# Renaming the scratch lists of precomputed squares and one readiness helper in the row-norm prologue of the hybrid encoder kernel

A Trainium2 kernel in raw Bass, reviewed for correctness before it was run.

## The reference

~~~python
import functools
import jax, jax.numpy as jnp
from jax import lax
import numpy as np
D_MODEL = 2048
BATCH = 1
SEQ = 512
DEPTH = 1
DEC_BATCH = 1
DEC_SEQ = 32
PAST_LEN = 128
CHUNK = 64
LEFT_CHUNKS = 8
WINDOW = LEFT_CHUNKS * CHUNK
BAND = (LEFT_CHUNKS + 1) * CHUNK
HEAD_DIM = 128
D_A = D_MODEL // 2
N_HEADS_A = D_A // HEAD_DIM
D_M = D_MODEL // 4
N_HEADS_M = D_M // HEAD_DIM
N_MEM = 256
D_RNN = D_MODEL // 4
N_RNN_BLOCKS = 8
RNN_BLOCK = D_RNN // N_RNN_BLOCKS
CONV_B = 4
LRU_C = 8.0
D_FF = 3 * D_MODEL
CONV_F = 3
REL_CLIP = 256
EPS = 1e-6
D_MIX = D_A + D_M + D_RNN
D_IN = 3 * D_A + D_M + 2 * D_RNN
SPLITS = (D_A, 2 * D_A, 3 * D_A, 3 * D_A + D_M, 3 * D_A + D_M + D_RNN)
NEG = -1e30
kernel_name = 'hybrid_stream_chunk_encoder'
def rmsnorm(x, g):
    xf = x.astype(jnp.float32)
    y = xf * lax.rsqrt(jnp.mean(xf * xf, axis=-1, keepdims=True) + EPS)
    return (y * g.astype(jnp.float32)).astype(x.dtype)
def causal_dwconv(x, past, w, b):
    width = w.shape[0]
    t = x.shape[1]
    xp = jnp.concatenate([past, x], axis=1)
    y = b
    for k in range(width):
        y = y + w[k] * xp[:, k:k + t]
    return y, xp[:, -(width - 1):]
def softmax_attend(q, k, v, bias):
    s = jnp.einsum('...qhd,...khd->...hqk', q, k).astype(jnp.float32) * (HEAD_DIM ** -0.5) + bias
    p = jax.nn.softmax(s, axis=-1)
    return jnp.einsum('...hqk,...khd->...qhd', p.astype(v.dtype), v)
def rel_bias(table, dist):
    idx = jnp.clip(dist, -REL_CLIP, REL_CLIP) + REL_CLIP
    return jnp.take(table, idx, axis=1).astype(jnp.float32)
def band_attention_prompt(q, k, v, rel_table):
    b, s, h, dh = q.shape
    nc = s // CHUNK
    pad = ((0, 0), (WINDOW, 0), (0, 0), (0, 0))
    kp = jnp.pad(k, pad)
    vp = jnp.pad(v, pad)
    idx = jnp.arange(nc)[:, None] * CHUNK + jnp.arange(BAND)[None, :]
    kb = kp[:, idx]
    vb = vp[:, idx]
    qb = q.reshape(b, nc, CHUNK, h, dh)
    dist = jnp.arange(CHUNK)[:, None] + WINDOW - jnp.arange(BAND)[None, :]
    valid = jnp.where(idx >= WINDOW, 0.0, NEG).astype(jnp.float32)
    bias = rel_bias(rel_table, dist)[None] + valid[:, None, None, :]
    out = softmax_attend(qb, kb, vb, bias[None])
    return out.reshape(b, s, h, dh)
def band_attention_sample(q, k, v, k_past, v_past, rel_table):
    p_len = k_past.shape[1]
    t = q.shape[1]
    kk = jnp.concatenate([k_past, k], axis=1)
    vv = jnp.concatenate([v_past, v], axis=1)
    dist = (p_len + jnp.arange(t))[:, None] - jnp.arange(p_len + t)[None, :]
    return softmax_attend(q, kk, vv, rel_bias(rel_table, dist)[None])
def memory_kv(mem, g_mem, w_mem_kv, g_k_m):
    b, n, _ = mem.shape
    k, v = jnp.split(rmsnorm(mem, g_mem) @ w_mem_kv, 2, axis=-1)
    k = rmsnorm(k.reshape(b, n, N_HEADS_M, HEAD_DIM), g_k_m)
    return k, v.reshape(b, n, N_HEADS_M, HEAD_DIM)
def _lin_combine(left, right):
    a1, b1 = left
    a2, b2 = right
    return a1 * a2, a2 * b1 + b2
def rg_lru(x, h0, w_a, b_a, w_i, b_i, lam):
    b, t, _ = x.shape
    xb = x.reshape(b, t, N_RNN_BLOCKS, RNN_BLOCK)
    def gate(w, bias):
        z = jnp.einsum('btni,nij->btnj', xb, w).reshape(b, t, D_RNN) + bias
        return jax.nn.sigmoid(z.astype(jnp.float32))
    r = gate(w_a, b_a)
    i = gate(w_i, b_i)
    log_a = -LRU_C * r * jax.nn.softplus(-lam.astype(jnp.float32))
    a = jnp.exp(log_a)
    u = jnp.sqrt(-jnp.expm1(2.0 * log_a)) * (i * x.astype(jnp.float32))
    a_cum, b_cum = lax.associative_scan(_lin_combine, (a, u), axis=1)
    h = a_cum * h0.astype(jnp.float32)[:, None] + b_cum
    return h.astype(x.dtype), h[:, -1].astype(x.dtype)
def trunk_layer(x, attn_a, mem_k, mem_v, b_conv_past, b_h0, f_conv_past,
                g_attn, w_in, g_q_a, g_k_a, g_q_m, conv_b_w, conv_b_b,
                w_rg_a, b_rg_a, w_rg_i, b_rg_i, lru_lambda, w_out,
                g_ffn, w_up, conv_f_w, conv_f_b, w_down):
    b, t, _ = x.shape
    z = rmsnorm(x, g_attn) @ w_in
    q_a, k_a, v_a, q_m, x_b, g_b = jnp.split(z, SPLITS, axis=-1)
    q_a = rmsnorm(q_a.reshape(b, t, N_HEADS_A, HEAD_DIM), g_q_a)
    k_a = rmsnorm(k_a.reshape(b, t, N_HEADS_A, HEAD_DIM), g_k_a)
    v_a = v_a.reshape(b, t, N_HEADS_A, HEAD_DIM)
    o_a = attn_a(q_a, k_a, v_a).reshape(b, t, D_A)
    q_m = rmsnorm(q_m.reshape(b, t, N_HEADS_M, HEAD_DIM), g_q_m)
    o_m = softmax_attend(q_m, mem_k, mem_v, 0.0).reshape(b, t, D_M)
    xc, b_conv_new = causal_dwconv(x_b, b_conv_past, conv_b_w, conv_b_b)
    h, b_h_new = rg_lru(xc, b_h0, w_rg_a, b_rg_a, w_rg_i, b_rg_i, lru_lambda)
    o_b = h * jax.nn.gelu(g_b)
    x = x + jnp.concatenate([o_a, o_m, o_b], axis=-1) @ w_out
    up = rmsnorm(x, g_ffn) @ w_up
    up, f_conv_new = causal_dwconv(up, f_conv_past, conv_f_w, conv_f_b)
    val, gt = jnp.split(up, 2, axis=-1)
    x = x + (jax.nn.gelu(gt) * val) @ w_down
    return x, k_a, v_a, b_conv_new, b_h_new, f_conv_new
def setup_inputs(seed: int = 0) -> dict:
    key = jax.random.key(seed)
    keys = jax.random.split(key, 40)
    counter = [0]
    f32 = jnp.float32
    def nk():
        k = keys[counter[0]]
        counter[0] += 1
        return k
    def nrm(shape, scale=1.0):
        return jax.random.normal(nk(), shape, f32) * scale
    def gain(shape):
        return 1.0 + 0.1 * nrm(shape)
    L = DEPTH
    a_rows = min(WINDOW, PAST_LEN)
    inputs = {
        'x_prompt': nrm((BATCH, SEQ, D_MODEL)),
        'x_sample': nrm((DEC_BATCH, DEC_SEQ, D_MODEL)),
        'cache_a_k': nrm((L, DEC_BATCH, a_rows, N_HEADS_A, HEAD_DIM)),
        'cache_a_v': nrm((L, DEC_BATCH, a_rows, N_HEADS_A, HEAD_DIM)),
        'cache_mem_k': nrm((L, DEC_BATCH, N_MEM, N_HEADS_M, HEAD_DIM)),
        'cache_mem_v': nrm((L, DEC_BATCH, N_MEM, N_HEADS_M, HEAD_DIM)),
        'cache_b_conv': nrm((L, DEC_BATCH, CONV_B - 1, D_RNN)),
        'state_b_h': nrm((L, DEC_BATCH, D_RNN), 0.5),
        'cache_f_conv': nrm((L, DEC_BATCH, CONV_F - 1, 2 * D_FF)),
        'mem_prompt': nrm((BATCH, N_MEM, D_MODEL)),
        'g_attn': gain((L, D_MODEL)),
        'w_in': nrm((L, D_MODEL, D_IN), D_MODEL ** -0.5),
        'g_q_a': gain((L, HEAD_DIM)),
        'g_k_a': gain((L, HEAD_DIM)),
        'rel_table': nrm((L, N_HEADS_A, 2 * REL_CLIP + 1), 0.3),
        'g_q_m': gain((L, HEAD_DIM)),
        'g_k_m': gain((L, HEAD_DIM)),
        'g_mem': gain((L, D_MODEL)),
        'w_mem_kv': nrm((L, D_MODEL, 2 * D_M), D_MODEL ** -0.5),
        'conv_b_w': nrm((L, CONV_B, D_RNN), CONV_B ** -0.5),
        'conv_b_b': nrm((L, D_RNN), 0.02),
        'w_rg_a': nrm((L, N_RNN_BLOCKS, RNN_BLOCK, RNN_BLOCK), RNN_BLOCK ** -0.5),
        'b_rg_a': nrm((L, D_RNN), 0.02),
        'w_rg_i': nrm((L, N_RNN_BLOCKS, RNN_BLOCK, RNN_BLOCK), RNN_BLOCK ** -0.5),
        'b_rg_i': nrm((L, D_RNN), 0.02),
    }
    a0 = jax.random.uniform(nk(), (L, D_RNN), f32, 0.9, 0.999)
    s = a0 ** (1.0 / LRU_C)
    inputs['lru_lambda'] = jnp.log(s) - jnp.log1p(-s)
    inputs['w_out'] = nrm((L, D_MIX, D_MODEL), D_MIX ** -0.5)
    inputs['g_ffn'] = gain((L, D_MODEL))
    inputs['w_up'] = nrm((L, D_MODEL, 2 * D_FF), D_MODEL ** -0.5)
    inputs['conv_f_w'] = nrm((L, CONV_F, 2 * D_FF), CONV_F ** -0.5)
    inputs['conv_f_b'] = nrm((L, 2 * D_FF), 0.02)
    inputs['w_down'] = nrm((L, D_FF, D_MODEL), D_FF ** -0.5)
    return inputs
def reference(x_prompt, x_sample, cache_a_k, cache_a_v, cache_mem_k, cache_mem_v,
              cache_b_conv, state_b_h, cache_f_conv, mem_prompt,
              g_attn, w_in, g_q_a, g_k_a, rel_table, g_q_m, g_k_m, g_mem, w_mem_kv,
              conv_b_w, conv_b_b, w_rg_a, b_rg_a, w_rg_i, b_rg_i, lru_lambda,
              w_out, g_ffn, w_up, conv_f_w, conv_f_b, w_down):
    xp, xs = x_prompt, x_sample
    bp, sp, _ = xp.shape
    keep = min(WINDOW, sp)
    ak_p, av_p, mk_p, mv_p, bc_p, bh_p, fc_p = [], [], [], [], [], [], []
    ak_s, av_s, bc_s, bh_s, fc_s = [], [], [], [], []
    for l in range(DEPTH):
        shared = (g_attn[l], w_in[l], g_q_a[l], g_k_a[l], g_q_m[l], conv_b_w[l], conv_b_b[l],
                  w_rg_a[l], b_rg_a[l], w_rg_i[l], b_rg_i[l], lru_lambda[l], w_out[l],
                  g_ffn[l], w_up[l], conv_f_w[l], conv_f_b[l], w_down[l])
        mem_k, mem_v = memory_kv(mem_prompt, g_mem[l], w_mem_kv[l], g_k_m[l])
        xp, k_a, v_a, bc, bh, fc = trunk_layer(
            xp, functools.partial(band_attention_prompt, rel_table=rel_table[l]),
            mem_k, mem_v,
            jnp.zeros((bp, CONV_B - 1, D_RNN), xp.dtype),
            jnp.zeros((bp, D_RNN), xp.dtype),
            jnp.zeros((bp, CONV_F - 1, 2 * D_FF), xp.dtype),
            *shared)
        ak_p.append(k_a[:, sp - keep:])
        av_p.append(v_a[:, sp - keep:])
        mk_p.append(mem_k)
        mv_p.append(mem_v)
        bc_p.append(bc)
        bh_p.append(bh)
        fc_p.append(fc)
        xs, k_a, v_a, bc, bh, fc = trunk_layer(
            xs, functools.partial(band_attention_sample, k_past=cache_a_k[l],
                                  v_past=cache_a_v[l], rel_table=rel_table[l]),
            cache_mem_k[l], cache_mem_v[l], cache_b_conv[l], state_b_h[l], cache_f_conv[l],
            *shared)
        ak_s.append(k_a)
        av_s.append(v_a)
        bc_s.append(bc)
        bh_s.append(bh)
        fc_s.append(fc)
    return (xp, xs,
            jnp.stack(ak_p), jnp.stack(av_p), jnp.stack(mk_p), jnp.stack(mv_p),
            jnp.stack(bc_p), jnp.stack(bh_p), jnp.stack(fc_p),
            jnp.stack(ak_s), jnp.stack(av_s), jnp.stack(bc_s), jnp.stack(bh_s), jnp.stack(fc_s))
_drawn_inputs = setup_inputs
def setup_inputs(seed=0):
    import zlib
    import numpy as np
    out = dict(_drawn_inputs(seed))
    spreads = {}
    factors = {'g_q_a': 5.729, 'g_q_m': 8.0, 'b_rg_a': 8.0, 'b_rg_i': 8.0, 'conv_f_b': 3.698}
    for name, (base, spread) in spreads.items():
        noise = np.random.default_rng([zlib.crc32(name.encode()), seed]).standard_normal(out[name].shape)
        drawn = base * np.exp(spread * noise) if base else spread * noise
        out[name] = __import__('jax').numpy.asarray(drawn.astype(out[name].dtype))
    for name, factor in factors.items():
        out[name] = (out[name] * factor).astype(out[name].dtype)
    return out
~~~

## The kernel before

This version passed the check below.

Parts that the change does not touch are left out, as marked.

~~~python
from contextlib import ExitStack
import concourse.bass as bass
from concourse import mybir
ALU = mybir.AluOpType
ACT = mybir.ActivationFunctionType
F32 = mybir.dt.float32
F32R = mybir.dt.float32r
P = 128
D = 2048
KT = D // P
SEQ, DEC = 512, 32
ROWS = SEQ + DEC
HALF = ROWS // 2
BODY = SEQ - HALF
N_MEM = 256
HA, HM = 8, 4
D_A, D_M, D_RNN = HA * P, HM * P, 512
RT = D_RNN // P
PAST = 128
D_FF = 6144
FT = D_FF // P
CB, CF = 4, 3
GROUP = 4
NG = FT // GROUP
EPS = 1e-6
MASKED = -1e30
CHUNK = 64
REL = 256
Q_TILES = SEQ // P
TILES = Q_TILES + 1
EXT = 640
PER_H = 3
U_MEM = 0
U_QX = U_MEM + 2 * HM
U_HEAD = U_QX + 2 * HM
U_GB = U_HEAD + 3 * HA
U_OUT = U_GB + RT
U_FF = U_OUT + KT
UP, DOWN = 2 * GROUP, KT * GROUP // 16
FF_PER = UP + DOWN
U_LOOP = U_FF + UP
DOWN_TILES = 16 // GROUP
FF_TILES = UP + KT
U_LAST = U_LOOP + FF_PER * (NG - 1)
PAR = {}
_n = 0
for _name, _w in (("g_attn", KT), ("g_mem", KT), ("g_ffn", KT), ("g_q_a", 1), ("g_k_a", 1),
                  ("g_q_m", 1), ("g_k_m", 1), ("conv_b_w", CB * RT), ("conv_b_b", RT),
                  ("b_rg_a", RT), ("b_rg_i", RT), ("lam", RT), ("h0", RT),
# ... lines 50 to 53 left out
N_PAR = _n
N_MEMROWS = 0
N_MEMK = 1
N_XROWS = N_MEMK + HM
N_QM = N_XROWS + 1
N_HEAD = N_QM + HM
N_X1ROWS = N_HEAD + 2 * HA
W_MEMV = 0
W_M = W_MEMV + HM
PER_M = TILES + 2
W_A = W_M + PER_M * HM
PER_A = 2 + TILES + 2
# ... lines 66 to 78 left out
def encoder(nc, xT, memT, cache_kT, cache_v, cache_mkT, cache_mv, params, rel_table, w_in,
            w_mem_kv, w_rg_a, w_rg_i, w_out, w_up, w_down,
            yT, kT_out, vT_out, mkT_out, mvT_out, b_conv_out, b_h_out, f_conv_out):
    with ExitStack() as ctx:
        def sb(name, shape, dt=F32):
            return ctx.enter_context(nc.sbuf_tensor(name, shape, dt))
        def sem(name):
            return ctx.enter_context(nc.semaphore(name))
        up_w = ROWS + 2 * (CF - 1)
        UP_W = up_w + DEC
        rows = sb("rows", [P, KT, ROWS])
        xh = sb("xh", [P, KT, ROWS], F32R)
        xl = sb("xl", [P, KT, ROWS], F32R)
# ... lines 92 to 109 left out
        ident = place(at, "ident", [P, P])
        mean_head = place(at, "mean_head", [P, P])
        z = place(at, "z", [P, 2, HALF])
        sq = place(at, "sq", [P, 2, HALF])
        sd = place(at, "sd", [P, 2, HALF])
        vT = place(at, "vT", [P, ROWS])
        memk = place(at, "memk", [P, HM, N_MEM])
        memv = place(at, "memv", [P, HM, 2, P])
        qT = place(at, "qT", [P, ROWS])
        kT = place(at, "kT", [P, ROWS])
        v_rows = place(at, "v_rows", [P, TILES, P])
        prob = [place(at, f"prob{t}", [P, max(t + 1, 2) * P]) for t in range(Q_TILES)]
        prob.append(place(at, "prob_s", [P, N_MEM]))
        probT = place(at, "probT", [P, 10 * P + 2 * DEC])
        bias = place(at, "bias", [P, 2, SEQ])
        past = place(at, "past", [P, 2, 4, P])
        rg = place(at, "rg", [P, 2, RT, P])
        xb = place(at, "xb", [P, ROWS + 2 * (CB - 1)])
        scale_q = place(at, "scale_q", [P, 2])
        lam = place(at, "lam", [P, 7, RT])
        row_max = place(at, "row_max", [P, TILES])
        row_neg = place(at, "row_neg", [P, TILES])
        row_sum = place(at, "row_sum", [P, TILES])
        row_inv = place(at, "row_inv", [P, TILES])
        b_last = place(at, "b_last", [P, RT, 2 * (CB - 1)])
        h_last = place(at, "h_last", [P, RT, 2])
        assert overlay + at[0] <= nc.sbuf_top, (at, nc.sbuf_top - overlay)
        at_ff = [0]
        hh = place(at_ff, "hh", [P, GROUP, ROWS], F32R)
        hl = place(at_ff, "hl", [P, GROUP, ROWS], F32R)
        upb = [place(at_ff, f"up{n}", [P, UP_W]) for n in range(2)]
        cv = [place(at_ff, f"conv{n}", [P, ROWS + CF - 1]) for n in range(2)]
        sd1 = place(at_ff, "sd1", [P, 2, HALF])
        sum1 = place(at_ff, "sum1", [P, ROWS])
        sq1 = place(at_ff, "sq1", [P, ROWS])
        assert overlay + at_ff[0] <= nc.sbuf_top, (at_ff, nc.sbuf_top - overlay)
        xc, ga, gi, dec, tan = (rows[:, n, :] for n in range(5))
        q_m = [rows[:, 5, :], rows[:, 6, :]]
        sum0, sq0 = qT[:, :], kT[:, :]
        early = [t[:, c, 0:N_MEM] for t in (z, sq, sd) for c in range(2)]
        early += [vT[:, 0:N_MEM], vT[:, N_MEM:2 * N_MEM]]
        early_x = [bias[:].rearrange("p c n -> p (c n)"), past[:].rearrange("p a c n -> p (a c n)"),
                   v_rows[:].rearrange("p t n -> p (t n)"), xb[:, CB - 1:]]
        early_x = [t[:, 0:ROWS] for t in early_x]
        spread, table = probT[0:HA, 0:EXT], probT[0:HA, EXT:EXT + 2 * REL + 1]
        slots = [ctx.enter_context(nc.psum_tensor(f"out{n}", [P, 2, 512], F32)) for n in range(4)]
        scores, flip = slots[2][:, 0, :], slots[2][:, 1, :]
        means = slots[3]
        ext_dram = nc.dram_tensor("bias_by_distance", [HA, EXT], F32, kind="Internal")
        skew_dram = nc.dram_tensor("bias_skewed", [HA, P, SEQ], F32, kind="Internal")
        raw_loaded = [sem("raw_loaded0"), sem("raw_loaded1")]
        hi_split = sem("hi_split")
        lo_split = sem("lo_split")
        tile_ready = sem("tile_ready")
        tile_read = sem("tile_read")
        xhi = sem("xhi")
        xlo = sem("xlo")
        rows_used = sem("rows_used")
        params_in = sem("params_in")
        conv_f_in = sem("conv_f_in")
        mem_in = [sem(f"mem_in{n}") for n in range(4)]
        x_in = [sem(f"x_in{n}") for n in range(4)]
        x_again = [sem(f"x_again{n}") for n in range(4)]
        table_in = sem("table_in")
        spread_ready = sem("spread_ready")
        ext_stored = sem("ext_stored")
        skew_stored = sem("skew_stored")
        bias_in = [sem("bias_in0"), sem("bias_in1")]
        bias_masked = sem("bias_masked")
        past_in = [sem("past_in0"), sem("past_in1")]
        rg_zeroed = sem("rg_zeroed")
        gates_in = sem("gates_in")
        consts = sem("consts")
        set_apart = sem("set_apart")
        pool_step = sem("pool_step")
        dve_step = sem("dve_step")
        act_step = sem("act_step")
        row_squares = sem("row_squares")
        sums_ready = sem("sums_ready")
        prepared = sem("prepared")
        lam_ready = sem("lam_ready")
        lam_exp = sem("lam_exp")
        squares = sem("squares")
# ... lines 193 to 245 left out
        def mem_vT(n):
            return vT[:, n % 2 * N_MEM:(n % 2 + 1) * N_MEM]
        def mem_steps(u):
            return {3: [("k", 0)], 4: [("k", 1)], 5: [("k", 2)], 6: [("k", 3), ("v", 0)],
# ... lines 250 to 276 left out
        def _(sp):
# ... lines 278 to 288 left out
            def load_past(a, keys, values):
                n = keys.shape[1] // P
                sp.dma_start(past[:, a % 2, 0:n, :].rearrange("p c n -> p (c n)"),
                             keys).then_inc(past_in[a % 2], 16)
                sp.dma_start(past[:, a % 2, 2:2 + n, :], values).then_inc(past_in[a % 2], 16)
            def m_past(m):
                if m == 0:
# ... lines 296 to 300 left out
            def head_loads(h, hr, flips=0, logits=0):
# ... lines 302 to 305 left out
                apart(sp, logits)
                sp.dma_start(bias[:, h % 2, :], skew_dram.ap()[hr] if isinstance(hr, int) else
                             skew_dram.ap()[bass.ds(hr, 1)].rearrange("o p n -> (o p) n")
                             ).then_inc(bias_in[h % 2], 16)
# ... lines 310 to 323 left out
            def store_v(h, hr, more=0):
                sp.wait_ge(tile_read, U_HEAD + PER_H * (h + 1) + PER_H * more)
                apart(sp, more)
                store(vT_out, hr, vT[:, :], v_out)
            n_early = PAR["conv_f_w"]
            sp.dma_start(par[:, 0:n_early], params[:, 0:n_early]).then_inc(params_in, 16)
            load(0, mem_w(0))
            for n in range(4):
                sp.dma_start(rows[:, 4 * n:4 * n + 4, 0:N_MEM],
                             k_major(memT)[:, 4 * n:4 * n + 4, :]).then_inc(mem_in[n], 16)
            load(1, mem_w(1))
# ... lines 335 to 343 left out
            for n in range(4):
                sp.dma_start(rows[:, 4 * n:4 * n + 4, :],
                             k_major(xT)[:, 4 * n:4 * n + 4, :]).then_inc(x_in[n], 16)
                if n < 3:
                    load(5 + n, mem_w(5 + n))
            load(U_QX, in_w(3 * D_A))
            sp.wait_ge(rg_zeroed, 1)
            for g, w in enumerate((w_rg_a, w_rg_i)):
                for b in range(2):
                    half = slice(CHUNK * b, CHUNK * (b + 1))
# ... lines 354 to 362 left out
            for n in range(3):
                store_mem_k(n)
            load(U_QX + 1, in_w(3 * D_A + D_M))
            store_mem_k(3)
            for n in range(HM):
# ... lines 368 to 371 left out
            for m in range(1, HM):
                for n in range(2):
                    load(U_QX + 2 * m + n, in_w(3 * D_A + n * D_M + m * P))
                if m >= 1:
                    m_past(m - 1)
# ... lines 377 to 414 left out
            for n in range(4):
                sp.dma_start(rows[:, 4 * n:4 * n + 4, :],
                             k_major(xT)[:, 4 * n:4 * n + 4, :]).then_inc(x_again[n], 16)
            with sp.Fori(0, 3) as i:
# ... lines 419 to 443 left out
            for a, b in zip(ends, ends[1:]):
                sp.wait_ge(tile_read, tiles_through(U_LAST - 1) + b)
                sp.dma_start(k_major(yT)[:, a:b, :], rows[:, a:b, :]).then_inc(y_out, 16)
            sp.wait_ge(mk_out, 16 * HM)
            for n in range(2):
                sp.wait_ge(mv_out[n], 16 * 2)
            sp.wait_ge(k_out, 16 * HA)
            sp.wait_ge(v_out, 16 * HA)
            sp.wait_ge(small_out, 16 * 3)
            sp.wait_ge(y_out, 16 * (len(ends) - 1))
        @block.gpsimd
        def _(pool):
            chain = Chain(pool, pool_step)
            nc.gpsimd.memset(mean_rows[:], 1.0 / D).then_inc(consts, 1)
            nc.gpsimd.memset(mean_head[:], 1.0 / P).then_inc(consts, 1)
            nc.gpsimd.memset(eps[:], EPS).then_inc(consts, 1)
            nc.gpsimd.memset(zero[:], 0.0).then_inc(consts, 1)
            chain.link(nc.gpsimd.memset(ident[:], 0.0))
            nc.gpsimd.affine_select(out=ident[:], in_=ident[:], compare_op=ALU.not_equal, fill=1.0,
                                    base=0, pattern=[[-1, P]], channel_multiplier=1
                                    ).then_inc(consts, 1)
            nc.gpsimd.memset(rg[:], 0.0).then_inc(rg_zeroed, 1)
            nc.gpsimd.memset(xb[:, 0:CB - 1], 0.0).then_inc(consts, 1)
            def sum_squares(total, square, width, ready, squared=[]):
                for k in range(KT):
                    ready(k)
                    tile = rows[:, k, 0:width]
                    if k == 0:
                        chain.link(nc.gpsimd.tensor_tensor(total[:, 0:width], tile, tile, ALU.mult))
                        continue
                    if k < KT - len(squared):
                        term = square[:, 0:width]
                        chain.link(nc.gpsimd.tensor_tensor(term, tile, tile, ALU.mult))
                    else:
                        term = squared[k - KT]
                    add = nc.gpsimd.tensor_tensor(total[:, 0:width], total[:, 0:width], term, ALU.add)
                    if k < KT - 1:
                        chain.link(add)
                add.then_inc(sums_ready, 1)
            def mem_ready(k):
                if k < KT - len(early):
                    pool.wait_ge(mem_in[k // 4], 16)
                else:
                    pool.wait_ge(row_squares, k - (KT - len(early)) + 1)
            sum_squares(sum0, sq0, N_MEM, mem_ready, early)
            pool.wait_ge(sums_ready, 1)
            pool.wait_ge(means_ready, N_MEMROWS + 1)
            def x_ready(k):
                if k < KT - len(early_x):
                    pool.wait_ge(x_in[k // 4], 16)
                else:
                    pool.wait_ge(row_squares, len(early) + k - (KT - len(early_x)) + 1)
            sum_squares(sum0, sq0, ROWS, x_ready, early_x)
            def mask(h, i=0):
                pool.wait_ge(bias_in[h % 2], 16 * (h // 2 + 1) + 16 * i)
                apart(pool, i)
                nc.gpsimd.memset(bias[0:CHUNK, h % 2, SEQ - CHUNK:SEQ], MASKED).then_inc(bias_masked, 1)
            mask(0)
            with pool.Fori(0, 3) as i:
                mask(1, i)
                mask(2, i)
            mask(HA - 1)
            pool.wait_ge(flip_read, flips_before(HM + HA))
            pool.wait_ge(mixed, RT)
            pool.wait_ge(k_out, 16 * HA)
            pool.wait_ge(v_out, 16 * HA)
            pool.wait_ge(xlo, 4 * KT)
            sum_squares(sum1, sq1, ROWS, lambda k: pool.wait_ge(tile_read, U_OUT + k + 1))
            for n in range(2):
                nc.gpsimd.memset(upb[n][:, 0:CF - 1], 0.0).then_inc(edges, 1)
        @block.scalar
        def _(act):
            def hi(u, more=0, tiles=0):
                if u:
                    act.wait_ge(hi_split, u + more)
                act.wait_ge(raw_loaded[u % 2], 16 * (u // 2 + 1) + 8 * more)
                if u >= 2:
                    act.wait_ge(tile_ready, tiles_through(u - 2) + tiles)
                nc.scalar.copy(wh[:, u % 2, :], raw[:, u % 2, :]).then_inc(hi_split, 1)
            def split_rows(gain, first, end, ready, at=11, between=None, tiles=range(KT)):
                for k in tiles:
                    ready(k)
                    src, dst = rows[:, k, first:end], xh[:, k, first:end]
                    if gain is None:
                        nc.scalar.copy(dst, src).then_inc(xhi, 1)
                    else:
                        nc.scalar.mul(dst, src, col(gain, k)).then_inc(xhi, 1)
                    if between and k == at:
                        between()
            def square(n, u, more=0, tiles=0, width=ROWS):
                act.wait_ge(tile_read, u + 1 + tiles)
                act.wait_ge(means_ready, n + more)
                src, dst = (z[:], sq[:]) if width == ROWS else (z[:, 0, 0:width], sq[:, 0, 0:width])
                nc.scalar.activation(dst, src, ACT.Square).then_inc(squares, 1)
            def root(n, more=0, width=ROWS, out=sd):
                act.wait_ge(means_ready, n + 1 + more)
                if n > 0:
# ... lines 541 to 543 left out
                else:
                    dst, src = out[:, 0, 0:width], means[:, 0, 0:width]
                nc.scalar.activation(dst, src, ACT.Sqrt, bias=eps[:]).then_inc(roots_ready, 1)
            def exps(a, t, more=0):
                act.wait_ge(logits_ready, TILES * a + t + 1 + TILES * more)
                n, w = (P if t < Q_TILES else DEC), keys(a, t)
                nc.scalar.activation(prob[t][0:n, 0:w], prob[t][0:n, 0:w], ACT.Exp,
                                     bias=row_neg[0:n, t:t + 1],
                                     accum_out=row_sum[0:n, t:t + 1]).then_inc(exps_ready, 1)
            def read_prob(a, t, more=0):
# ... lines 554 to 572 left out
            def read_output(a, s, slot, more=0):
                w = flips_before(a + 1) - 2 + s
                act.wait_ge(flip_ready, w + 1 + PER_A * more)
                n, at = (SEQ, 0) if s == 0 else (DEC, SEQ)
                dst = rows[:, slot, at:at + n] if isinstance(slot, int) else \
                    rows[:, bass.ds(slot, 1), at:at + n].rearrange("p o n -> p (o n)")
                nc.scalar.copy(dst, flip[:, 0:n]).then_inc(flip_read, 1)
            def memory_head(m, beat):
# ... lines 581 to 598 left out
            def recurrence(j, beat, last=False):
                if (beat == 2) != last:
                    return
                if beat == 0:
                    act.wait_ge(xb_ready, j + 1)
                    w, b = col("conv_b_w", (CB - 1) * RT + j), col("conv_b_b", j)
                    chain.link(nc.scalar.activation(xc[:, 0:SEQ], xb[:, CB - 1:CB - 1 + SEQ],
                                                    ACT.Identity, bias=b, scale=w))
                    at = SEQ + 2 * (CB - 1)
                    nc.scalar.activation(xc[:, SEQ:ROWS], xb[:, at:at + DEC], ACT.Identity,
                                         bias=b, scale=w).then_inc(b_tap, 1)
                if beat in (2, 3):
                    n = beat - 2
                    act.wait_ge(gate_ready, 2 * j + n + 1)
                    nc.scalar.activation(halves((ga, gi)[n]), means[:, :, 0:HALF], ACT.Sigmoid,
                                         bias=col(("b_rg_a", "b_rg_i")[n], j)).then_inc(gate_open, 1)
                if beat == 4:
                    act.wait_ge(lam_ready, 1)
                    act.wait_ge(gate_open, 2 * j + 1)
                    chain.link(nc.scalar.activation(dec, ga, ACT.Exp, scale=lam[:, 6, j:j + 1]))
                    nc.scalar.activation(tan, ga, ACT.Tanh, scale=lam[:, 0, j:j + 1]
                                         ).then_inc(decay_ready, 1)
                if beat == 5:
                    act.wait_ge(ratio_ready, j + 1)
                    nc.scalar.activation(tan, tan, ACT.Sqrt, bias=zero[:]).then_inc(scale_ready, 1)
            def head_norm(beat, h, q_or_k, i=0):
                n = N_HEAD + 2 * h + q_or_k
                if beat == 0:
                    square(n, U_HEAD + PER_H * h + q_or_k, 4 * i, 2 * PER_H * i)
                else:
                    root(n, 4 * i)
            chain = Chain(act, act_step)
            act.wait_ge(consts, 6)
            act.wait_ge(params_in, 16)
            act.wait_ge(prepared, 1)
            nc.scalar.activation(lam[:, 1, :], lam[:, 0, :], ACT.Exp, scale=-1.0).then_inc(lam_exp, 1)
            hi(0)
            split_rows("g_mem", 0, N_MEM, lambda k: act.wait_ge(mem_in[k // 4], 16))
            hi(1)
            for n, term in enumerate(early):
                nc.scalar.activation(term, rows[:, KT - len(early) + n, 0:N_MEM], ACT.Square
                                     ).then_inc(row_squares, 1)
            def read_mem_v(n):
                act.wait_ge(flip_ready, n + 1)
                nc.scalar.copy(memv[:, n], flip[:, 0:N_MEM].rearrange("p (c n) -> p c n", c=2)
                               ).then_inc(flip_read, 1)
            def x_ready(k):
                act.wait_ge(x_in[k // 4], 16)
            hi(2)
            hi(3)
            root(N_MEMROWS, width=N_MEM)
            for u in range(3, U_QX):
                hi(u + 1)
                for what, n in mem_steps(u):
                    if what == "k":
                        square(N_MEMK + n, n, width=N_MEM)
                        root(N_MEMK + n, width=N_MEM)
                tiles = x_early(u)
                split_rows("g_attn", N_MEM, ROWS, x_ready, tiles=tiles[:6])
                if u in (6, 7):
                    read_mem_v(u - 6)
                split_rows("g_attn", N_MEM, ROWS, x_ready, tiles=tiles[6:])
            for n, term in enumerate(early_x):
                nc.scalar.activation(term, rows[:, KT - len(early_x) + n, :], ACT.Square
                                     ).then_inc(row_squares, 1)
            def x_again_ready(k):
                if k == 0:
                    act.wait_ge(rows_used, 1)
                if k == KT // 2:
                    act.wait_ge(tile_ready, U_QX)
            split_rows("g_attn", 0, N_MEM, x_again_ready, tiles=range(KT // 4))
            read_mem_v(2)
            split_rows("g_attn", 0, N_MEM, x_again_ready, 11, lambda: hi(U_QX + 1), range(KT // 4, KT))
            read_mem_v(HM - 1)
            for m in range(HM):
                u = U_QX + 2 * m
                if m >= 1:
                    hi(u + 1)
                    for beat in range(4):
                        if beat == 0 and m >= 2:
                            memory_head(m - 2, 8)
                        recurrence(m - 1, beat)
                        memory_head(m - 1, beat)
                        recurrence(m - 1, beat, True)
                if m == 0:
                    root(N_XROWS)
                    hi(u + 2)
                square(N_QM + m, u)
                for beat in range(4, 8):
                    if beat == 5:
                        if m >= 1:
                            hi(u + 2)
                        root(N_QM + m)
                    if m >= 1:
                        recurrence(m - 1, beat)
                        memory_head(m - 1, beat)
            for beat in range(12):
                if beat in (4, 8):
                    head_norm(0, 0, beat // 4 - 1)
                if beat in (0, 5, 8):
                    hi(U_HEAD + 1 + beat // 4)
                if beat == 0:
                    memory_head(HM - 2, 8)
                if beat in (5, 9):
                    head_norm(1, 0, beat // 4 - 1)
                if beat < 9:
                    recurrence(HM - 1, beat)
                    memory_head(HM - 1, beat)
                    recurrence(HM - 1, beat, True)
            def period(h, hr, i=0):
                u, more = U_HEAD + PER_H * h, 2 * PER_H * i
                for beat in range(12):
                    if beat in (4, 8):
                        head_norm(0, h, beat // 4 - 1, i)
                    if beat % 4 == 0:
                        hi(u + 1 + beat // 4, more, more)
                    if beat in (5, 9):
                        head_norm(1, h, beat // 4 - 1, i)
# ... lines 717 to 726 left out
            for beat in range(12):
                if beat % 4 == 0:
                    hi(U_GB + 1 + beat // 4)
                band_head(HA - 1, HA - 1, beat)
                if beat in (7, 11):
                    gelu_gate(beat // 4 - 1)
            hi(U_OUT)
            gelu_gate(2)
            def o_ready(k):
# ... lines 736 to 741 left out
                if k >= HA + HM:
                    act.wait_ge(mixed, k - HA - HM + 1)
            split_rows(None, 0, ROWS, o_ready, 11, lambda: hi(U_OUT + 1))
            for n in range(1, 4):
                hi(U_OUT + n + 1)
            with act.Fori(0, 2) as i:
                for n in range(4):
                    hi(U_OUT + 5 + n, 4 * i, 4 * i)
            for u in range(U_OUT + 13, U_FF + 1):
                hi(u)
            def x1_ready(k):
                act.wait_ge(tile_read, U_OUT + k + 1)
                if k == 0:
                    act.wait_ge(rows_used, 2 + 3)
                if k == KT // 2:
                    act.wait_ge(tile_ready, U_FF)
            split_rows("g_ffn", 0, ROWS, x1_ready, 11, lambda: hi(U_FF + 1))
            act.wait_ge(conv_f_in, 16)
            root(N_X1ROWS, out=sd1)
            def feed(g0, i=0, gr=0):
                order = ff_order(g0)
                u = U_FF if g0 == 0 else U_LOOP
                for pos, (kind, j, gate) in enumerate(order):
                    if g0 or pos:
                        hi(u + pos + 1, FF_PER * i, FF_TILES * i)
                    last = order[pos - 1] if pos else ("up", GROUP - 1, 1)
                    if pos or g0:
# ... lines 769 to 772 left out
            def up_tile(g, i, gr, unit, held):
# ... lines 774 to 782 left out
                nc.scalar.activation(cv[gate][:], upb[gate][:, CF - 1:up_w], ACT.Identity,
                                     bias=col("conv_f_b", tile),
                                     scale=col("conv_f_w", tile + (CF - 1) * 2 * FT)
                                     ).then_inc(f_tap, 1)
# ... lines 787 to 803 left out
            up_tile(NG - 1, 0, NG - 1, ("up", GROUP - 1, 1), False)
            hi(U_LAST + 1)
            for q in range(1, DOWN - 1):
                hi(U_LAST + q + 1)
        @block.vector
        def _(dve):
            chain = Chain(dve, dve_step)
            link = chain.link
            def lo(u, more=0):
# ... lines 813 to 815 left out
                nc.vector.tensor_tensor(wl[:, u % 2, :], raw[:, u % 2, :],
                                        wh[:, u % 2, :].bitcast(F32), ALU.subtract).then_inc(lo_split, 1)
            def split_rows(count, gain, first, end, at=11, between=None, tiles=range(KT)):
                for k in tiles:
                    dve.wait_ge(xhi, count + k + 1)
                    src, high, dst = (t[:, k, first:end] for t in (rows, xh, xl))
                    if gain is None:
                        ins = nc.vector.tensor_tensor(dst, src, high.bitcast(F32), ALU.subtract)
# ... lines 824 to 829 left out
            def psum(t):
                if t < U_QX:
                    return mem_bank(t)
                return slots[t % 2][:, :, 0:HALF]
# ... lines 834 to 841 left out
            def read_v(u, v, more=0, more_v=0, width=ROWS):
# ... lines 843 to 854 left out
                if width == ROWS:
                    dst, src, r = halves(vT[:, :]), psum(u), rstd[:]
                else:
                    dst, src, r = mem_vT(v), psum(u), rstd[:, 0, 0:width]
                nc.vector.tensor_tensor(dst, src, r, ALU.mult).then_inc(tile_read, 1)
            def normalise(n, dst, gain, more=0, width=ROWS):
                dve.wait_ge(roots_ready, n + 1 + more)
                if width == ROWS:
                    r, src = sd[:], z[:]
                    dst = halves(dst)
                else:
                    r, src = sd[:, 0, 0:width], z[:, 0, 0:width]
                link(nc.vector.reciprocal(r, r))
                nc.vector.scalar_tensor_tensor(dst, src, gain, r, ALU.mult, ALU.mult).then_inc(normed, 1)
# ... lines 869 to 874 left out
            def logits(a, t, more=0):
# ... lines 876 to 882 left out
                else:
# ... lines 884 to 886 left out
                    first = SEQ - w if t < Q_TILES else Q_TILES * P - PAST - P
                    add = bias[0:n, h % 2, first:first + w]
                apart(dve, more)
                link(nc.vector.tensor_tensor_reduce(
# ... lines 891 to 905 left out
            def recurrence(j, beat):
                def tap(k):
                    return col("conv_b_w", k * RT + j)
                if beat == 0:
                    u = U_QX + 2 * j + 1
                    dve.wait_ge(tile_ready, u + 1)
                    src = psum(u)
# ... lines 913 to 945 left out
                if beat == 6:
                    dve.wait_ge(scale_ready, j + 1)
                    link(nc.vector.tensor_tensor(gi, gi, tan, ALU.mult))
                    out = rows[:, HA + HM + j, :]
                    nc.vector.tensor_tensor_scan(out[:, 0:SEQ], dec[:, 0:SEQ], gi[:, 0:SEQ], 0.0,
                                                 ALU.mult, ALU.add)
# ... lines 952 to 959 left out
            L = [lam[:, n, :] for n in range(7)]
# ... lines 961 to 965 left out
            lo(0)
            split_rows(0, "g_mem", 0, N_MEM)
            lo(1)
            dve.wait_ge(lam_exp, 1)
# ... lines 970 to 987 left out
            lo(3)
            row_factor(N_MEMROWS, sd, N_MEM)
            for u in range(3, U_QX):
                for step, (what, n) in enumerate(mem_steps(u)):
                    if what == "k":
                        read_z(n, N_MEMK + n, width=N_MEM)
# ... lines 994 to 997 left out
                    if what == "k":
                        normalise(N_MEMK + n, memk[:, n, :], col("g_k_m"), width=N_MEM)
                split_rows(KT, "g_attn", N_MEM, ROWS, tiles=x_early(u))
            split_rows(2 * KT, "g_attn", 0, N_MEM, tiles=range(KT // 4))
            read_v(U_QX - 1, HM - 1, width=N_MEM)
            split_rows(2 * KT, "g_attn", 0, N_MEM, 11, lambda: lo(U_QX + 1), range(KT // 4, KT))
            for m in range(HM):
                u = U_QX + 2 * m
                if m >= 1:
                    for beat in range(4):
# ... lines 1008 to 1011 left out
                if m == 0:
                    row_factor(N_XROWS, sd)
                read_z(u, N_QM + m)
                if m == 0:
# ... lines 1016 to 1056 left out
            def mix_g(j):
                dve.wait_ge(g_gelu, j + 1)
                out = halves(rows[:, HA + HM + j, :])
                v.tensor_tensor(out, z[:], out, ALU.mult).then_inc(mixed, 1)
                dve.wait_ge(mixed, j + 1)
# ... lines 1062 to 1074 left out
            def last_gate():
                read_g(3)
                mix_g(3)
            split_rows(3 * KT, None, 0, ROWS, KT // 2 - 1, last_gate, range(KT // 2))
            split_rows(3 * KT, None, 0, ROWS, 11, lambda: lo(U_OUT + 1), range(KT // 2, KT))
            def add_mix(m, mm, more=0):
                t = U_OUT + m
                dve.wait_ge(tile_ready, t + 1 + more)
                if isinstance(mm, int):
                    x = halves(rows[:, mm, :])
                else:
                    x = rows[:, bass.ds(mm, 1), :].rearrange("p o (c n) -> p (o c) n", c=2)
                v.tensor_tensor(x, psum(t), x, ALU.add).then_inc(tile_read, 1)
            for m in range(3):
# ... lines 1089 to 1094 left out
            with dve.Fori(0, 3) as i:
                for n in range(4):
                    lo(U_OUT + 5 + n, 4 * i)
                    add_mix(3 + n, 4 * i + 3 + n, 4 * i)
            split_rows(4 * KT, "g_ffn", 0, ROWS, tiles=range(KT // 2))
            add_mix(KT - 1, KT - 1)
            dve.wait_ge(tile_read, U_FF)
            split_rows(4 * KT, "g_ffn", 0, ROWS, 11, lambda: lo(U_FF + 1), range(KT // 2, KT))
            row_factor(N_X1ROWS, sd1)
            dve.wait_ge(conv_f_in, 16)
# ... lines 1105 to 1146 left out
            def add_down(u, q, more=0):
                t = tiles_through(u) - DOWN_TILES
                for n in range(DOWN_TILES):
                    x = halves(rows[:, DOWN_TILES * q + n, :])
                    dve.wait_ge(tile_ready, t + n + 1 + more)
                    v.tensor_tensor(x, slots[(t + n) % 4][:, :, 0:HALF], x, ALU.add).then_inc(tile_read, 1)
            def feed(g0, i=0, gr=0):
                order = ff_order(g0)
                u = U_FF if g0 == 0 else U_LOOP
                for pos, (kind, q, _) in enumerate(order):
                    if g0 or pos:
                        lo(u + pos + 1, FF_PER * i)
# ... lines 1159 to 1179 left out
        def _(pe):
            mm = nc.tensor.matmul
            def products(out, weights, high, low, first, last):
                w_high, w_low = weights
                for c, (dst, hs, ls) in enumerate(zip(out, high, low)):
                    mm(dst, w_high, hs, start=first, stop=False)
                    mm(dst, w_high, ls, start=False, stop=False)
                for c, (dst, hs) in enumerate(zip(out, high)):
                    ins = mm(dst, w_low, hs, start=False, stop=last)
                return ins
            def unit(u, between=lambda beat: None, more=0, first=None, width=ROWS, tiles=None, bank=None,
                     stage_ends=False):
                pe.wait_ge(lo_split, u + 1 + more)
                t = tiles_through(u) - 1
                tiles = more if tiles is None else tiles
                slot = slots[t % 2] if bank is None else slots[bank]
                reuse = 4 if t < U_QX or t >= U_FF + 2 else 2
                if t >= reuse:
                    pe.wait_ge(tile_read, t - reuse + 1 + tiles)
                n = [(0, width)] if width < HALF else [(0, HALF), (HALF, ROWS)]
                out = [slot[:, c, 0:b - a] for c, (a, b) in enumerate(n)]
                if width < HALF:
                    out = [mem_bank(t)]
# ... lines 1203 to 1458 left out
_INS = ["xT", "memT", "cache_kT", "cache_v", "cache_mkT", "cache_mv", "params", "rel_table",
        "w_in", "w_mem_kv", "w_rg_a", "w_rg_i", "w_out", "w_up", "w_down"]
_OUTS = [("yT", (D, ROWS)), ("kT", (HA, P, ROWS)), ("vT", (HA, P, ROWS)), ("mkT", (HM, P, N_MEM)),
         ("mvT", (HM, P, N_MEM)), ("b_conv", (P, RT, 2 * (CB - 1))), ("b_h", (P, RT, 2)),
         ("f_conv", (P, 2 * FT, 4))]
def kernel(**inputs):
# ... lines 1465 to 1468 left out
    a = {name: np.asarray(x) for name, x in inputs.items()}
    def tiles(x):
        x = x.reshape(*x.shape[:-1], x.shape[-1] // P, P)
        return np.moveaxis(x, -1, 0).reshape(P, -1)
    def past(x):
        x = x.reshape(x.shape[0], -1, P)
        return x.transpose(2, 1, 0).reshape(P, -1)
# ... lines 1476 to 1494 left out
    for name in _INS:
        x = np.ascontiguousarray(laid[name])
        arrays[f"in_{name}"] = x
        args.append(nc.dram_tensor(f"in_{name}", x.shape, mb.dt.from_np(x.dtype),
                                   kind="ExternalInput").ap())
    for name, shape in _OUTS:
        args.append(nc.dram_tensor(f"out_{name}", shape, mb.dt.from_np(np.dtype(np.float32)),
# ... lines 1502 to 1519 left out
~~~

## The change

The row norms of the memory rows and of the x rows are summed on GpSimd, with the last few squares computed on the scalar engine into buffers that are still idle at that point. The edit gives those two lists of borrowed buffers names that say what they hold, `mem_squares` and `x_squares`. It also calls the readiness callback for the remaining columns of x `x_rest_ready`. The instruction stream, the waits and the addresses are meant to stay as they were.

~~~diff
--- before.py
+++ after.py
@@ -145,13 +145,13 @@
         assert overlay + at_ff[0] <= nc.sbuf_top, (at_ff, nc.sbuf_top - overlay)
         xc, ga, gi, dec, tan = (rows[:, n, :] for n in range(5))
         q_m = [rows[:, 5, :], rows[:, 6, :]]
         sum0, sq0 = qT[:, :], kT[:, :]
-        early = [t[:, c, 0:N_MEM] for t in (z, sq, sd) for c in range(2)]
-        early += [vT[:, 0:N_MEM], vT[:, N_MEM:2 * N_MEM]]
-        early_x = [bias[:].rearrange("p c n -> p (c n)"), past[:].rearrange("p a c n -> p (a c n)"),
+        mem_squares = [t[:, c, 0:N_MEM] for t in (z, sq, sd) for c in range(2)]
+        mem_squares += [vT[:, 0:N_MEM], vT[:, N_MEM:2 * N_MEM]]
+        x_squares = [bias[:].rearrange("p c n -> p (c n)"), past[:].rearrange("p a c n -> p (a c n)"),
                    v_rows[:].rearrange("p t n -> p (t n)"), xb[:, CB - 1:]]
-        early_x = [t[:, 0:ROWS] for t in early_x]
+        x_squares = [t[:, 0:ROWS] for t in x_squares]
         spread, table = probT[0:HA, 0:EXT], probT[0:HA, EXT:EXT + 2 * REL + 1]
         slots = [ctx.enter_context(nc.psum_tensor(f"out{n}", [P, 2, 512], F32)) for n in range(4)]
         scores, flip = slots[2][:, 0, :], slots[2][:, 1, :]
         means = slots[3]
@@ -480,21 +480,21 @@
                     if k < KT - 1:
                         chain.link(add)
                 add.then_inc(sums_ready, 1)
             def mem_ready(k):
-                if k < KT - len(early):
+                if k < KT - len(mem_squares):
                     pool.wait_ge(mem_in[k // 4], 16)
                 else:
-                    pool.wait_ge(row_squares, k - (KT - len(early)) + 1)
-            sum_squares(sum0, sq0, N_MEM, mem_ready, early)
+                    pool.wait_ge(row_squares, k - (KT - len(mem_squares)) + 1)
+            sum_squares(sum0, sq0, N_MEM, mem_ready, mem_squares)
             pool.wait_ge(sums_ready, 1)
             pool.wait_ge(means_ready, N_MEMROWS + 1)
             def x_ready(k):
-                if k < KT - len(early_x):
+                if k < KT - len(x_squares):
                     pool.wait_ge(x_in[k // 4], 16)
                 else:
-                    pool.wait_ge(row_squares, len(early) + k - (KT - len(early_x)) + 1)
-            sum_squares(sum0, sq0, ROWS, x_ready, early_x)
+                    pool.wait_ge(row_squares, len(mem_squares) + k - (KT - len(x_squares)) + 1)
+            sum_squares(sum0, sq0, ROWS, x_ready, x_squares)
             def mask(h, i=0):
                 pool.wait_ge(bias_in[h % 2], 16 * (h // 2 + 1) + 16 * i)
                 apart(pool, i)
                 nc.gpsimd.memset(bias[0:CHUNK, h % 2, SEQ - CHUNK:SEQ], MASKED).then_inc(bias_masked, 1)
@@ -634,10 +634,10 @@
             nc.scalar.activation(lam[:, 1, :], lam[:, 0, :], ACT.Exp, scale=-1.0).then_inc(lam_exp, 1)
             hi(0)
             split_rows("g_mem", 0, N_MEM, lambda k: act.wait_ge(mem_in[k // 4], 16))
             hi(1)
-            for n, term in enumerate(early):
-                nc.scalar.activation(term, rows[:, KT - len(early) + n, 0:N_MEM], ACT.Square
+            for n, term in enumerate(mem_squares):
+                nc.scalar.activation(term, rows[:, KT - len(mem_squares) + n, 0:N_MEM], ACT.Square
                                      ).then_inc(row_squares, 1)
             def read_mem_v(n):
                 act.wait_ge(flip_ready, n + 1)
                 nc.scalar.copy(memv[:, n], flip[:, 0:N_MEM].rearrange("p (c n) -> p c n", c=2)
@@ -657,19 +657,19 @@
                 split_rows("g_attn", N_MEM, ROWS, x_ready, tiles=tiles[:6])
                 if u in (6, 7):
                     read_mem_v(u - 6)
                 split_rows("g_attn", N_MEM, ROWS, x_ready, tiles=tiles[6:])
-            for n, term in enumerate(early_x):
-                nc.scalar.activation(term, rows[:, KT - len(early_x) + n, :], ACT.Square
+            for n, term in enumerate(x_squares):
+                nc.scalar.activation(term, rows[:, KT - len(x_squares) + n, :], ACT.Square
                                      ).then_inc(row_squares, 1)
-            def x_again_ready(k):
+            def x_rest_ready(k):
                 if k == 0:
                     act.wait_ge(rows_used, 1)
                 if k == KT // 2:
                     act.wait_ge(tile_ready, U_QX)
-            split_rows("g_attn", 0, N_MEM, x_again_ready, tiles=range(KT // 4))
+            split_rows("g_attn", 0, N_MEM, x_rest_ready, tiles=range(KT // 4))
             read_mem_v(2)
-            split_rows("g_attn", 0, N_MEM, x_again_ready, 11, lambda: hi(U_QX + 1), range(KT // 4, KT))
+            split_rows("g_attn", 0, N_MEM, x_rest_ready, 11, lambda: hi(U_QX + 1), range(KT // 4, KT))
             read_mem_v(HM - 1)
             for m in range(HM):
                 u = U_QX + 2 * m
                 if m >= 1:
~~~

## The check

The check is the build for the chip, then a run in the instruction-level simulator with its race detector on. The run must end, and the outputs must be finite and agree with the reference within bounds. The ways it can end:

A. it passes
B. a data race: two accesses to the same memory (SBUF, PSUM or DRAM) that nothing orders, a PSUM bank conflict among them
C. a semaphore race: a wait that different increments can meet, or an increment or clear that is not ordered with a wait and can change what the wait sees
D. deadlock or hang: instructions wait on each other for ever, whether the build finds the cycle, the simulator stops, or the run times out
E. NaN or inf turns up in an output or on the way
F. wrong values: finite, but they differ from the reference by more than the check allows
G. a read of memory that was never written or still holds another tile's data, or an access out of bounds
H. the build refuses the kernel: no space, an operand or instruction that the hardware rules do not allow, or a check of the builder such as low-precision accumulation
I. the chip stops the program with an error

## The review, before the run

The diff replaces three Python names: `early` by `mem_squares`, `early_x` by `x_squares`, and `x_again_ready` by `x_rest_ready`. The previous version passed, so two things need settling. One is whether any emitted instruction, wait value or address differs. The other is whether every name still resolves.

**Buffers behind the lists.** `mem_squares` is built from the same expressions in the same order: `z`, `sq` and `sd` with two halves each, then the two halves of `vT`. That makes 8 entries of 256 columns. `x_squares` still has four entries cut by `[:, 0:ROWS]`. The widths are 1024 (`bias`), 1024 (`past`), 640 (`v_rows`) and 547 (`xb[:, CB - 1:]`), all at least 544. The GpSimd memset of `xb[:, 0:CB - 1]` covers columns 0 to 2, so it stays disjoint from the last entry.

**`row_squares` counts.** The scalar engine increments 8 times for memory and 4 times for x, 12 in all.
- `mem_ready` waits for `k - 8 + 1`, which is 1 to 8 for k = 8 to 15.
- The pool's `x_ready` waits for `8 + k - 12 + 1`, which is 9 to 12 for k = 12 to 15.
- These match the producers in order. The source rows are `KT - len(mem_squares) + n` and `KT - len(x_squares) + n`.
- `term = squared[k - KT]` gives index -8 for k = 8 and -4 for k = 12, the first element of each list. Producer and consumer agree.

**Reuse of the borrowed space.** The scalar engine's `root(N_MEMROWS, width=N_MEM)` writes `sd[:, 0, 0:256]`, which is `mem_squares[4]`. It waits on `means_ready`, which follows `sums_ready`, which the pool's last add increments. That order is unchanged. Waits for later overwrites of `bias`, `past`, `v_rows` and `xb` lie outside the diff and are unaltered.

**`x_rest_ready`.** It is defined in the scalar block, and both of its calls there are renamed. The body is the same. Tile 0 waits `rows_used >= 1` in the `range(KT // 4)` call. Tile 8 waits `tile_ready >= U_QX` = 8 in the `range(KT // 4, KT)` call. The `between` lambda still runs `hi(U_QX + 1)` at k = 11. The semaphore list `x_again` is a different name, is still defined, and is still used by the sync engine's reload.

**Shadowing.** The new names sit near `squares` (a semaphore), `square` (a scalar-engine function and a parameter of `sum_squares`) and `squared` (a parameter). None is equal to a new name, so `.then_inc(squares, 1)` still reaches the semaphore. The lists are assigned in `encoder` and only read in the nested engine functions, so they remain ordinary closure variables. `x_early(u)` and `n_early` are separate identifiers and keep their definitions.

**Syntax.** The continuation line of `x_squares` is inside brackets, so its indentation does not matter.

**Numerics, PSUM banks, loops.** No operand, dtype, scale, matmul flag or loop bound changes. Trip counts and per-trip semaphore offsets are identical.

**Least trusted place.** The risk is a leftover use of `early` or `early_x` in the lines not shown. The likeliest spot is the sync engine just before x is loaded over the memory rows, where a wait on `row_squares` could use `len(early)`. Such a leftover would raise a NameError while the kernel is built. All visible uses in the setup, pool and scalar blocks are converted. A consistent rename that even covers a local callback suggests that the whole file was searched. A collision with an unseen definition of a new name is less likely still.

Chances: A 95%, B 0.5%, C 0.5%, D 0.5%, E 0.3%, F 0.7%, G 0.5%, H 2%, I 0%.

Forecast: A

## The result

The version passed the check.

## Why

The version passes because the edit changes names and leaves every emitted value as it was in a version that already passed. Three places carried the risk.

**Counts on `row_squares`.** The scalar engine increments it once per entry of `mem_squares` (8) and once per entry of `x_squares` (4). The pool's memory pass waits for `k - (KT - len(mem_squares)) + 1`, which is 1 to 8 for k = 8 to 15. Its x pass waits for `len(mem_squares) + k - (KT - len(x_squares)) + 1`, which is 9 to 12 for k = 12 to 15. Among the increments printed, the one that first meets each wait is that of the square about to be read.

The two lists differ in length, so one swapped name would matter. With `len(x_squares)` as the first term, the x waits become 5 to 8. The eight memory squares already meet those, and nothing would hold the pool's read behind the scalar engine's write into `bias`, `past`, `v_rows` or `xb`. That would be a data race (not run).

**Which rows are squared.** The scalar engine squares `rows[:, KT - len(x_squares) + n, :]`, tiles 12 to 15. The pool stops squaring for itself at `if k < KT - len(squared):` and takes `squared[k - KT]`, index -4 for k = 12. Both ends use the length of the same list. With `len(mem_squares)` in the scalar line, tiles 8 to 11 would be squared a second time and tiles 12 to 15 would be missing from the sum. The values would be finite and wrong (not run).

**Names and scope.** The lists are built in `encoder` before the semaphores, and the engine functions read them as closures. The same scope later runs `squares = sem("squares")`. A list called plain `squares` would be replaced by that semaphore before the engine functions use it (not run). The names `mem_squares` and `x_squares` collide with nothing printed. `x_rest_ready` is renamed at its definition and at both calls, and the semaphore list `x_again` keeps its name and its use `.then_inc(x_again[n], 16)`.

A leftover `early`, `early_x` or `x_again_ready` on any line that runs while the kernel is built would raise a NameError. The passing build shows that no executed line holds one, the left-out lines included.

The buffers are the same slices in the same order. The narrowest x entry is `xb[:, CB - 1:]` with 547 columns, cut to 544. The GpSimd memset of `xb[:, 0:CB - 1]` touches columns 0 to 2 and stays clear of it.

The evidence does not settle everything. No run compares the two instruction streams, so their identity is read from the diff. The tensor-engine lines that tie `means_ready` to `sums_ready` are left out. That the borrowed buffers are free again before their next owners write them rests on the earlier pass and on this one.

## On a chip

A simulator pass does not show the accuracy of the chip's activation tables for other inputs. The Trainium skill's page "ScalarE: Activation LUTs" gives `Sqrt` a loose error budget, and the norms go through `ACT.Sqrt`. No run on a chip is shown for either version.

## The review in hindsight

The forecast was right. The step that decided it was working both sets of waits out with numbers, 1 to 8 and 9 to 12, against 8 and 4 increments, and then checking that `squared[k - KT]` starts at the first element of each list. That reduced the question to whether every name resolves. The review placed its largest remaining doubt there, in the lines left out, and gave a refused build 2%.

One statement went further than the printed code. The review says that the scalar engine's wait on `means_ready` "follows `sums_ready`, which the pool's last add increments". The increment by the pool is printed, in `add.then_inc(sums_ready, 1)`, but the wait and increment on the tensor engine are not. The ordering is plausible and the change does not touch it. The safer ground was that the same waits stood in a version that passed.

## What to carry to other kernels

When a rename touches lists whose lengths feed semaphore waits and row indices, recompute each wait and each index from the new names. Two lists of different length swapped in one expression can still build and yet lose an order or a term. Check each new name against every other binding in the same scope, a semaphore with a similar name included, and check that every use of the old name is gone.
